# A change to a kernel

A Trainium2 kernel in raw Bass. Each change is traced through the code before it is run; then its result is given, and at the end why.

## The inputs

From the reference program:

~~~python
D_MODEL = 1024
BATCH = 1
SEQ = 1024
DEPTH = 1
GRID_W = 64
CTX_LEN = 256
CHUNK = 128
GMLP_HEADS = 4
GMLP_W = D_MODEL // 2
GMLP_DH = GMLP_W // GMLP_HEADS
MLSTM_HEADS = 4
MLSTM_W = D_MODEL // 2
MLSTM_DH = MLSTM_W // MLSTM_HEADS
D_MIX = GMLP_W + MLSTM_W
CONV_W = 3
N_EXPERTS = 16
EC_FACTOR = 2
D_EXPERT = 2 * D_MODEL
EPS = 1e-6
U_COL = 0
VG_COL = GMLP_W
Q_COL = 2 * GMLP_W
O_COL = Q_COL + MLSTM_W
K_COL = O_COL + MLSTM_W
PROJ_W = K_COL + 2 * MLSTM_W + 4 * MLSTM_HEADS
kernel_name = 'hybrid_gmlp_mlstm_expert_choice_dit_block'
_drawn_inputs = setup_inputs
def setup_inputs(seed: int = 0) -> dict:
    key = jax.random.key(seed)
    ks = jax.random.split(key, 22)
    nrm = lambda k, shape, s: jax.random.normal(k, shape, jnp.float32) * s
    f_bias = jnp.linspace(3.0, 6.0, MLSTM_HEADS, dtype=jnp.float32)
    return {
        'x': nrm(ks[0], (BATCH, SEQ, D_MODEL), 1.0),
        'c': nrm(ks[1], (BATCH, D_MODEL), 1.0),
        'ctx': nrm(ks[2], (BATCH, CTX_LEN, D_MODEL), 1.0),
        'c_ctx': nrm(ks[3], (D_MODEL,), 1.0),
        'w_mod': nrm(ks[4], (DEPTH, D_MODEL, 6 * D_MODEL), 0.5 * D_MODEL ** -0.5),
        'b_mod': nrm(ks[5], (DEPTH, 6 * D_MODEL), 0.02),
        'norm_mix_g': 1.0 + nrm(ks[6], (DEPTH, D_MODEL), 0.02),
        'w_in': nrm(ks[7], (DEPTH, D_MODEL, PROJ_W), D_MODEL ** -0.5),
        'conv_q': nrm(ks[8], (DEPTH, CONV_W, MLSTM_W), CONV_W ** -0.5),
        'conv_k': nrm(ks[9], (DEPTH, CONV_W, MLSTM_W), CONV_W ** -0.5),
        'b_igate': nrm(ks[10], (DEPTH, 2, MLSTM_HEADS), 0.1),
        'b_fgate': f_bias + nrm(ks[11], (DEPTH, 2, MLSTM_HEADS), 0.1),
        'gmlp_ws': nrm(ks[12], (DEPTH, GMLP_HEADS, CHUNK, CHUNK), CHUNK ** -0.5),
        'gmlp_bs': 1.0 + nrm(ks[13], (DEPTH, GMLP_HEADS, CHUNK), 0.02),
        'mlstm_norm_g': 1.0 + nrm(ks[14], (DEPTH, MLSTM_W), 0.02),
        'w_out': nrm(ks[15], (DEPTH, D_MIX, D_MODEL), D_MIX ** -0.5),
        'norm_ffn_g': 1.0 + nrm(ks[16], (DEPTH, D_MODEL), 0.02),
        'w_router': nrm(ks[17], (DEPTH, D_MODEL, N_EXPERTS), D_MODEL ** -0.5),
        'w_gate_e': nrm(ks[18], (DEPTH, N_EXPERTS, D_MODEL, D_EXPERT), D_MODEL ** -0.5),
        'w_up_e': nrm(ks[19], (DEPTH, N_EXPERTS, D_MODEL, D_EXPERT), D_MODEL ** -0.5),
        'w_down_e': nrm(ks[20], (DEPTH, N_EXPERTS, D_EXPERT, D_MODEL), D_EXPERT ** -0.5),
        'final_g': 1.0 + nrm(ks[21], (D_MODEL,), 0.02),
    }
def setup_inputs(seed=0):
    import zlib
    import numpy as np
    out = dict(_drawn_inputs(seed))
    spreads = {}
    factors = {'ctx': 16.374,
     'norm_mix_g': 7.75,
     'b_igate': 64.0,
     'gmlp_bs': 8.0,
     'mlstm_norm_g': 8.0,
     'norm_ffn_g': 8.0,
     'final_g': 7.372}
    for name, (base, spread) in spreads.items():
        noise = np.random.default_rng([zlib.crc32(name.encode()), seed]).standard_normal(out[name].shape)
        drawn = base * np.exp(spread * noise) if base else spread * noise
        out[name] = jnp.asarray(drawn.astype(out[name].dtype))
    for name, factor in factors.items():
        out[name] = (out[name] * factor).astype(out[name].dtype)
    return out
~~~

## The kernel

This version passes the check below. Parts that the changes do not touch are left out, as marked.

~~~python
import math
import concourse.bass as bass
from contextlib import ExitStack
from concourse import mybir
ALU = mybir.AluOpType
ACT = mybir.ActivationFunctionType
AX = mybir.AxisListType
F32 = mybir.dt.float32
F32R = mybir.dt.float32r
BF16 = mybir.dt.bfloat16
U32 = mybir.dt.uint32
P = 128
# ... lines 13 to 15 left out
def hybrid_block(nc, x, c, ctx, c_ctx, w_mod, b_mod, norm_mix_g, w_in, conv_q, conv_k, b_igate, b_fgate,
                 gmlp_ws, gmlp_bs, mlstm_norm_g, w_out, norm_ffn_g, w_router, w_gate_e, w_up_e,
                 w_down_e, final_g, out, ffn_in, stream, modrows):
    D = x.shape[2]
    T = x.shape[1]
    TC = ctx.shape[1]
    KT = D // P
    NT = T // P
    NTC = TC // P
    NE = w_router.shape[2]
    CAP = 2 * T // NE
    H = gmlp_ws.shape[1]
    W = H * P
    DE = w_gate_e.shape[3]
    ROWS = 32 + H
    TA = TC + T
    V1 = P + 1
    R64 = 2 * H * NT
    LOG_INV_SCALE = 0.5 * math.log(P)
    assert CAP == P and W == 512 and D == 1024 and H == 4 and R64 == 64 and NTC == 2
# ... lines 36 to 42 left out
    MOD_A = 2 * D // W
    MOD_B = 6 * D // W - MOD_A
    MOD_ORDER = [0, 2, 1, 3]
    MBQ = KT // 2
    HW = W // 2
    HP = [K0, K0 + HW, V0, V0 + HW, W, W + HW, 0, HW, Q0, Q0 + HW, O0, O0 + HW]
    HALF = 512
    NH2 = T // HALF
    GROUPS = [("g", h, 0, 0) for h in range(NH2)] + [("k", ct, h, 0) for ct in range(2) for h in range(NH2)]
# ... lines 52 to 66 stand in the diff
    XR = 4
    X2 = 3
    MSLOT = 2
    ESLOT = 4
    GUC = DE // W
    DK = KT * W // D
# ... lines 73 to 79 stand in the diff
        KB = 1024
        SMALL, G2R, RA, HT, YG, KTR, VTR, QVR, YMR, TAIL, TOP = (
            0, 2816, 6912, 39680, 105216, 121600, 137984, 158624, 175008, 191392, 212856)
        HS, SR, KN, WK = HT, HT + 16 * KB, HT + 32 * KB, HT + 48 * KB
        def at(off, name, shape, dt=F32):
            return nc.alloc_sbuf_tensor_at(name, shape, dt, offset=BASE + off)
        def region(a, b):
            top = [a]
            def take(name, shape, dt=F32):
                off = top[0]
                size = math.prod(shape[1:]) * (2 if dt == BF16 else 4)
                top[0] = off + (size + 31) // 32 * 32
                assert top[0] <= b, (name, top[0], b)
                return at(off, name, shape, dt)
            return take
# ... lines 95 to 108 left out
        floorc = sm("floorc", [P, 1])
        identb = sm("identb", [P, P], BF16)
        gbias = sm("gbias", [P, 1])
        g2row = at(G2R, "g2row", [P, D])
        vecs = at(G2R, "vecs", [P, P])
        wsraw = at(G2R + 512, "wsraw", [P, H, P])
        wsT = at(G2R, "wsT", [P, H, P])
        bsb = at(G2R + 2 * KB, "bsb", [P, H, P])
        bdm = at(G2R, "bdm", [P, H, P], F32R)
        bdf = at(G2R + 2 * KB, "bdf", [P, H, P], F32R)
# ... lines 119 to 124 stand in the diff
        hTh = at(HT + 32 * KB, "hTh", [P, KT, T], F32R)
        hcr = at(YG, "hcr", [P, KT, TC])
        hcl = at(YG, "hcl", [P, KT, TC], F32R)
        hch = at(YG + 8 * KB, "hch", [P, KT, TC], F32R)
        moda = [at(o, f"moda{n}", [P, KT, W]) for n, o in enumerate((HT + 32 * KB, HT + 48 * KB, KTR, QVR))]
        wgr = at(VTR, "wgr", [P, KT, P])
        wgl = at(VTR, "wgl", [P, KT, P], F32R)
        wgh = at(VTR + 4 * KB, "wgh", [P, KT, P], F32R)
        mrow = at(VTR + 8 * KB, "mrow", [2, MOD_A, W])
        xs = [at(o + i % 4 * 4 * KB, f"xs{i}", [P, D]) for i, o in enumerate([YMR] * 4 + [RA + 16 * KB] * 4)]
        ygT = at(YG, "ygT", [P, H, T])
        kT = at(KTR, "kT", [P, H, T])
        vt = at(VTR, "vt", [P, NTC + NT, H, V1])
        qT = at(QVR, "qT", [P, H, T])
        vg = at(QVR, "vg", [P, NT, W])
        ymT = at(YMR, "ymT", [P, H, T])
        ygTl = at(YG, "ygTl", [P, H, T], F32R)
        ygTh = at(RA + 16 * KB, "ygTh", [P, H, T], F32R)
        ymTl = at(YMR, "ymTl", [P, H, T], F32R)
        ymTh = [at(VTR + ((NTC + n) * H * V1 * 4 + 31) // 32 * 32, f"ymTh{n}", [P, H, P], F32R) for n in range(NT)]
        wor = [at(o, f"wor{n}", [P, KT, W]) for n, o in enumerate((RA, KTR))]
        wol = [at(o, f"wol{n}", [P, KT, W], F32R) for n, o in enumerate((RA, KTR))]
        woh = [at(o, f"woh{n}", [P, KT, W], F32R) for n, o in enumerate((KN, SR))]
        mbw = at(YMR, "mbw", [P, 3, 2, W])
        macc = at(YMR + 12 * KB, "macc", [P, 2, W])
# ... lines 150 to 152 left out
        rI = rq("rI", [R64, P])
        rF = rq("rF", [R64, P])
        rN = rq("rN", [R64, P])
        rB = rq("rB", [R64, P])
        rM = rq("rM", [R64, P])
        rE = rq("rE", [R64, P])
        rW = rq("rW", [R64, P])
        rX = rq("rX", [R64, P])
        tM = rq("tM", [R64, P])
        tX = rq("tX", [R64, P])
        ci, cw = gi[:, 0:TC], gi[:, TC:2 * TC]
# ... lines 164 to 168 left out
        knc = at(TAIL, "knc", [P, NTC, H, P])
        vwc = at(TAIL + 4 * KB, "vwc", [P, NTC, H, V1])
        sel = at(TAIL, "sel", [P, 2 * NT, P], F32R)
        state = tl("state", [P, 2, H, V1])
        cols = tl("cols", [P, 3 * R64 + NTC * ROWS])
        maskb = tl("maskb", [P, 2, H, P], BF16)
        xM = tl("xM", [P, P], F32R)
        xF = tl("xF", [P, P], F32R)
# ... lines 177 to 180 left out
        decb = tl("decb", [P, R64])
        den = tl("den", [P, 2, 3, H])
        onesel = tl("onesel", [P, MOD_B, MOD_B])
# ... lines 184 to 189 left out
        nmc = tl("nmc", [ROWS, 1])
        mpc = tl("mpc", [R64, 1])
        nmend = tl("nmend", [R64, 1])
# ... lines 193 to 245 left out
        ps = es.enter_context(nc.psum_tensor("ps", [P, 8, 512], F32))
# ... lines 247 to 256 left out
        mod_in = [sem(f"mod_in{i}") for i in range(MOD_A)]
        hp_in = [sem(f"hp_in{i}") for i in range(2)]
        hp_hi = sem("hp_hi")
        hp_lo = sem("hp_lo")
# ... lines 261 to 284 left out
        pj_free = sem("pj_free")
# ... lines 286 to 290 left out
        row_dve = sem("row_dve")
        row_act = sem("row_act")
# ... lines 293 to 351 left out
        e_in = [sem(f"e_in{i}") for i in range(ESLOT)]
# ... lines 353 to 379 left out
            def link(ins):
                n[0] += 1
                ins.then_inc(s, 1)
                eng.wait_ge(s, n[0])
# ... lines 384 to 393 left out
        VROW = {}
# ... lines 395 to 409 left out
        ORDER = [chunk(s) for s in range(NT, NS)]
# ... lines 411 to 434 left out
        def _(pool):
# ... lines 436 to 461 left out
            for t in range(XS, NTC + NT):
                pool.wait_ge(xt_ready, t - XS + 1)
                pool.dma_start(xs[t % XS][:], xf[(t - NTC) * P:(t - NTC + 1) * P, :]).then_inc(x_in[t % XS], 16)
# ... lines 465 to 473 left out
            pool.wait_ge(xt_ready, NTC + NT)
            pool.wait_ge(mod_in[MOD_A - 1], 16)
# ... lines 476 to 485 left out
            pool.wait_ge(pj_done, GAT["gc", 0, 0] + 1)
            pool.memset(vt[:, :, :, P:V1], 1.0).then_inc(consts_in, 1)
            for q in range(3, MOD_B * MBQ):
                mod_load(q)
            pool.wait_ge(modb_done, MOD_B - 1)
# ... lines 491 to 493 left out
            pool.dma_start(modrows.rearrange("a (i n) -> (a i) n", n=W), macc[0:MOD_B, 0, :]).then_inc(modrows_out, 16)
            pool.wait_ge(cols_ready, 1)
            pool.wait_ge(pj_free, GAT["v", NT - 1, 1] + 1)
            for s in range(NSU):
# ... lines 498 to 500 left out
                else:
                    pool.wait_ge(pj_done, len(GROUPS))
                w = col("W", d, c0).unsqueeze(2).to_broadcast([P, H, V1])
                pool.tensor_tensor(vw[:, s % 2], vt[:, NTC + c0], w, ALU.mult).then_inc(vw_done, 1)
# ... lines 505 to 561 left out
        def _(sp):
            def half_piece(i):
                if i >= 2:
                    sp.wait_ge(pj_done, HP_LAST[i - 2] + 1)
                sp.dma_start(hpr[i % 2][:], win[:, :, HP[i]:HP[i] + HW]).then_inc(hp_in[i % 2], 16)
# ... lines 567 to 578 left out
            sp.wait_ge(pj_free, NH2)
# ... lines 580 to 589 left out
            sp.wait_ge(pj_done, HP_LAST[len(HP) - 2] + 1)
# ... lines 591 to 595 left out
            def load(e, m):
# ... lines 597 to 604 left out
                sp.dma_start(dst, src).then_inc(e_in[m % ESLOT], 16)
            for m in range(EC):
                if m < ESLOT:
                    sp.wait_ge(op_done, NT + 1)
                else:
                    sp.wait_ge(lo_done, 2 * (m - ESLOT + 1))
                load(0, m)
            with sp.Fori(1, NE) as e:
                for m in range(EC):
                    sp.wait_ge(lo_done, e * (2 * EC) + 2 * (m - ESLOT + 1))
                    load(e, m)
            sp.wait_ge(lo_done, 2 * EC * (NE - 1) + 2 * (EC - 2))
# ... lines 617 to 624 left out
        def _(act):
# ... lines 626 to 640 left out
            def token_square(t):
# ... lines 642 to 645 left out
                act.activation(stat[:, 1, t:t + 1], stat[:, 0, t:t + 1], ACT.Sqrt, bias=epsc[:],
                               scale=1.0 / D).then_inc(ss_ready, 1)
            def norm_copy(t):
# ... lines 649 to 651 left out
                act.activation(dst, ps[:, tbank(t), :].rearrange("p (k t) -> p k t", k=hk), ACT.Copy).then_inc(xt_free_a, 1)
            def gates_high():
                act.wait_ge(gates_in, 8 * 16)
                act.activation(wgh[:], wgr[:], ACT.Copy).then_inc(hp_hi, 1)
            def piece_high(i):
                act.wait_ge(hp_in[i % 2], 16 * (i // 2 + 1))
                act.activation(hph[i % 2][:], hpr[i % 2][:], ACT.Copy).then_inc(hp_hi, 1)
            for what in HEAD_ACT:
                if what == "g":
                    gates_high()
                elif what == "w":
                    piece_high(0)
                else:
                    {"t": token_square, "e": norm_copy}[what[0]](int(what[1:]))
            for k in range(KT):
                act.wait_ge(h_mod, k + 1 if k < KT // 2 else k + 1 + KT // 2)
                act.activation(hTh[:, k], hTr[:, k], ACT.Copy).then_inc(h_hi, 1)
            act.wait_ge(h_mod, 2 * KT)
            act.activation(hch[:], hcr[:], ACT.Copy).then_inc(h_hi, 1)
            act.wait_ge(ws_t, 1)
            act.activation(wsT[:], ps[:, 6, :].rearrange("p (h q) -> p h q", h=H), ACT.Copy).then_inc(wsT_ready, 1)
            def take(g, dst, src, f=ACT.Copy):
                act.wait_ge(pj_done, g + 1)
                act.activation(dst, src, f).then_inc(pj_free, 1)
            def take_gates(g, a, n):
                act.wait_ge(pj_done, g + 1)
                act.activation(gi[:, a:a + n], ps[0:ROWS, pbank(g), 0:n], ACT.Identity, bias=gbias[0:ROWS, :])
                act.activation(gf[:, a:a + n], ps[64:64 + ROWS, pbank(g), 0:n], ACT.Identity,
                               bias=gbias[64:64 + ROWS, :]).then_inc(pj_free, 1)
            def take_raw(kind, ct):
                for h in range(NH2):
                    g = GAT[kind, ct, h]
                    take(g, raw[:, 1 + h * HALF:1 + (h + 1) * HALF], ps[:, pbank(g), :])
            def take_rawc(ct):
                g = GAT["kc", ct, 0]
                take(g, rawc[:, 1:1 + TC], ps[:, pbank(g), 0:TC])
# ... lines 688 to 694 left out
            piece_high(1)
# ... lines 696 to 698 left out
            take_gates(GAT["gc", 0, 0], 0, TC)
# ... lines 700 to 702 left out
            act.wait_ge(row_dve, 1)
            act.activation(rN[:], rN[:], ACT.Exp)
            link(act.activation(cn, cn, ACT.Exp))
            act.activation(rN[:], rN[:], ACT.Ln, bias=1.0)
            act.activation(cn, cn, ACT.Ln, bias=1.0).then_inc(row_act, 1)
# ... lines 708 to 711 left out
            piece_high(2)
# ... lines 713 to 719 left out
            silu_k(3)
            act.wait_ge(conv_done, 7)
            take_rawc(3)
            silu_kc(2)
            act.wait_ge(conv_done, 8)
# ... lines 725 to 762 stand in the diff
                    take(g, ygT[:, ct, h * HALF:(h + 1) * HALF], ps[:, pbank(g), :], ACT.Gelu_apprx_tanh)
                if ct == 0:
                    act.wait_ge(vgstat_ready, 1)
                    act.activation(rsd[:, :, 0], mvg[:, :, 1], ACT.Sqrt, bias=epsc[:]).then_inc(vgroot_ready, 1)
                    piece_high(7)
                if ct == 2:
                    piece_high(8)
            piece_high(9)
            act.wait_ge(s_free, NT)
            for ct in range(H):
# ... lines 773 to 775 left out
                if ct == 2:
                    piece_high(10)
# ... lines 778 to 782 left out
            for ct in range(H):
                for h in range(NH2):
                    g = GAT["o", ct, h]
                    act.wait_ge(pj_done, g + 1)
                    half_o = ymT[:, ct, h * HALF:(h + 1) * HALF]
                    link(act.activation(half_o, ps[:, pbank(g), :], ACT.Sigmoid))
                    act.activation(half_o, half_o, ACT.Copy,
                                   scale=vcol[:, VROW["mlstm_g"] + ct:VROW["mlstm_g"] + ct + 1]).then_inc(pj_free, 1)
                if ct == 0:
                    piece_high(11)
            def out_high(i):
                n, k = WO_TURN[i]
                if i in (0, 2):
                    act.wait_ge(hp_in[n], 16 * (len(HP) // 2 + 1))
                act.activation(woh[n][:, k:k + 2], wor[n][:, k:k + 2], ACT.Copy).then_inc(wo_hi, 1)
            def head_roots(i):
                act.wait_ge(hstat_ready, i + 1)
                for c1 in ROOTS[i]:
                    last = act.activation(rsd[:, c1], mv[:, c1, :, 1], ACT.Sqrt, bias=epsc[:])
                last.then_inc(hroot_ready, 1)
            def head_scale(n):
                act.wait_ge(hscale_ready, n // 4 + 1)
                for h in range(H):
                    last = act.activation(hs[:, ORDER[n], h], hs[:, ORDER[n], h], ACT.Identity,
                                          scale=rsd[:, ORDER[n], h:h + 1], bias=mv[:, ORDER[n], h, 0:1])
                last.then_inc(hn_ready, 1)
            def gated_high(n):
                act.wait_ge(ym_ready, n + 1)
                act.activation(ymTh[ORDER[n]][:], ymT[:, :, ORDER[n] * P:(ORDER[n] + 1) * P], ACT.Copy).then_inc(ym_hi, 1)
            act.wait_ge(cols_ready, 1)
            for s in range(NS + 1):
                if s < NS:
# ... lines 815 to 819 left out
                    for h in range(H):
                        last = act.activation(et[:, s % 2, h], ps[:, 2, h * P:(h + 1) * P], ACT.Exp,
                                              bias=ub[:, h:h + 1])
                    last.then_inc(e_done, 1)
                    if s < NT:
                        act.wait_ge(qk_done, s + 1)
                        act.activation(sS[:, c0], ps[:, 1, :].rearrange("p (h t) -> p h t", h=H),
                                       ACT.Copy).then_inc(sk_c, 1)
                        act.wait_ge(kt_t, s + 1)
                        act.activation(kn[:, c0], ps[:, 0, :].rearrange("p (h d) -> p h d", h=H),
                                       ACT.Copy).then_inc(sk_c, 1)
# ... lines 831 to 838 left out
                if s > NT:
# ... lines 840 to 842 left out
                    for h in range(H):
                        last = act.activation(htmp[:, s % 2, h], num_view(h // 2, s - 1)[:, h % 2, 0:P], ACT.Copy,
                                              scale=den[:, (s - 1) % 2, 2, h:h + 1])
                    last.then_inc(h_scaled, 1)
                if 1 <= s <= H:
                    act.activation(ygTh[:, s - 1], ygT[:, s - 1], ACT.Copy).then_inc(yg_hi, 1)
# ... lines 849 to 869 left out
            def feature_copy(t):
# ... lines 871 to 873 left out
                act.activation(h2T[:, t % 2], two(6, 8).rearrange("p (k t) -> p k t", k=KT),
                               ACT.Copy).then_inc(h2_c, 1)
            def stream_square(t):
# ... lines 877 to 881 left out
                act.activation(stat[:, 1, t:t + 1], stat[:, 0, t:t + 1], ACT.Sqrt, bias=epsc[:],
                               scale=1.0 / D).then_inc(ss2_ready, 1)
# ... lines 884 to 906 left out
            act.activation(eaff[:], eaff[:], ACT.Exp).then_inc(ex_done, 1)
            def features_high(e, r):
                act.wait_ge(xe_t, 2 * e + r + 1)
                hk = KT // 2
                act.activation(xeh[:, r * hk:(r + 1) * hk], ps[:, fbank(e, r), :].rearrange("p (k t) -> p k t", k=hk),
                               ACT.Copy).then_inc(xeh_done, 1)
            def split_high(e, m, first):
                if m % 2 == 0:
                    pm = m // 2
                    act.wait_ge(e_in[pm % ESLOT], e * (16 * EC // ESLOT) + 16 * (pm // ESLOT + 1))
                if not first or m >= 4:
                    act.wait_ge(mm_done, e * (2 * EC) + m - 3)
                act.activation(whv[m % 4], eview(m), ACT.Copy).then_inc(hi_done, 1)
            def final_root(t):
# ... lines 921 to 924 left out
                act.activation(stat[:, 1, t:t + 1], stat[:, 0, t:t + 1], ACT.Sqrt, bias=epsc[:],
                               scale=1.0 / D).then_inc(froot_ready, 1)
            def expert(e, first, last):
                for m in range(2 * EC):
# ... lines 929 to 932 left out
                    if m % 4 == 3 and 7 <= m < 4 * GUC + 4:
                        q = (m - 7) // 4
                        act.wait_ge(mm_done, e * (2 * EC) + 4 * q + 4)
# ... lines 936 to 938 left out
                    if m % 4 == 1 and 9 <= m < 4 * GUC + 6:
                        q = (m - 9) // 4
                        act.wait_ge(hid_t, e * GUC + q + 1)
                        act.activation(hidh[:, 4 * q:4 * q + 4], ps[:, 4, :].rearrange("p (k t) -> p k t", k=4),
                                       ACT.Copy).then_inc(hidh_done, 1)
# ... lines 944 to 961 left out
            act.activation(lastst[:, 2, 0:1], lastst[:, 1, 0:1], ACT.Sqrt, bias=epsc[:],
                           scale=1.0 / D).then_inc(tok_root, 1)
        @block.tensor
        def _(pe):
# ... lines 966 to 997 left out
            def keep_clock(bank, stationary, moving, n):
                for _ in range(n):
# ... lines 1000 to 1003 left out
            def operands(g, k):
                kind, i, h, p = GROUPS[g]
                wr_h, wr_l = hph[p % 2], hpl[p % 2]
                if kind == "g":
                    s = slice(i * HALF, (i + 1) * HALF)
                    return wgh[:, k], wgl[:, k], hTh[:, k, s], hTl[:, k, s]
                if kind == "gc":
                    return wgh[:, k], wgl[:, k], hch[:, k], hcl[:, k]
                if kind == "vc":
                    s = slice(i * P, (i + 1) * P)
# ... lines 1014 to 1019 stand in the diff
                    return wr_h[:, k, ct], wr_l[:, k, ct], hch[:, k], hcl[:, k]
# ... lines 1021 to 1027 stand in the diff
                pe.wait_ge(h_lo, k + 1)
                for g in range(WAVE):
                    last = mm3(pout(g), *operands(g, k), k == 0, k == KT - 1)
                    if k == KT - 1:
                        last.then_inc(pj_done, 1)
                if k == 0:
# ... lines 1034 to 1037 left out
                if k == 5:
                    pe.wait_ge(ws_in, 16)
                    pe.wait_ge(moda_ready, 4)
                    for h in range(H):
                        last = pe.transpose(ps[:, 6, h * P:(h + 1) * P], wsraw[:, h], ident[:])
                    last.then_inc(ws_t, 1)
# ... lines 1044 to 1050 stand in the diff
                last.then_inc(pj_done, 1)
            def mod_reduce(i):
                pe.wait_ge(macc_ready, i + 1)
                if i == 0:
                    pe.wait_ge(consts_in, 2)
                mm(ps[0:MOD_B, 7, :], onesel[:, i, :], macc[:, i % 2, :], i == 0, i == MOD_B - 1).then_inc(modb_done, 1)
            def chain_ends():
                pe.wait_ge(row_dve, 2)
                pe.wait_ge(wsT_ready, 1)
                pe.transpose(ps[0:1, 6, 0:R64], mxc[:, 0:1], ident[0:R64, 0:R64])
                pe.transpose(ps[0:1, 6, R64:2 * R64], mxc[:, 1:2], ident[0:R64, 0:R64])
                pe.transpose(ps[0:1, 6, 2 * R64:2 * R64 + ROWS], mcc[:, 0:1], ident[0:ROWS, 0:ROWS])
                pe.transpose(ps[0:1, 6, 2 * R64 + ROWS:2 * R64 + 2 * ROWS], mcc[:, 1:2],
                             ident[0:ROWS, 0:ROWS]).then_inc(row_pe, 1)
            def chain_back():
                pe.wait_ge(row_dve, 3)
                pe.wait_ge(row_act, 2)
                mm(ps[:, 6, 256:256 + R64], ones[0:1, :], decn[:].rearrange("p g c -> p (g c)"), True, True)
                mm(ps[0:R64, 6, 400:401], mprow_n, ones[0:1, 0:1], True, True).then_inc(row_pe, 1)
            mprow_n = mpn[:].rearrange("p g c -> p (g c)")
            def row_columns():
                pe.wait_ge(row_act, 3)
                for n, t in enumerate((rI, rW, rE)):
                    pe.transpose(ps[:, 6, n * R64:(n + 1) * R64], t[:], ident[0:R64, 0:R64])
                for n in range(NTC):
                    last = pe.transpose(ps[:, 6, 3 * R64 + n * ROWS:3 * R64 + (n + 1) * ROWS],
                                        cw[:, n * P:(n + 1) * P], ident[0:ROWS, 0:ROWS])
                last.then_inc(row_pe, 1)
            def ctx_keys():
                pe.wait_ge(k_ready, 2 * H)
                for n in range(NTC):
# ... lines 1082 to 1084 left out
            def ctx_state(d):
                pe.wait_ge(ckt_c, NTC)
# ... lines 1087 to 1089 left out
                for h in range(H):
                    for n in range(NTC):
                        last = mm(ps[:, 4 + h // 2, h % 2 * V1:(h % 2 + 1) * V1], knc[:, n, h], vwc[:, n, h],
                                  n == 0, n == NTC - 1)
                last.then_inc(cst_done, 1)
            for g in range(WAVE, GAT["q", 0, 0]):
                group(g)
                if g == 13:
# ... lines 1098 to 1126 stand in the diff
            pe.wait_ge(cols_ready, 1)
            for n in range(NT):
                if n >= 2:
                    pe.wait_ge(s_free, n - 1)
                for h in range(H):
                    last = mm(ps[:, 6 + n % 2, h * P:(h + 1) * P], vg[:, n, h * P:(h + 1) * P], wsT[:, h], True, True)
                last.then_inc(s_done, 1)
            for g in range(GAT["q", 0, 0], len(GROUPS)):
# ... lines 1135 to 1156 left out
            def back(s):
# ... lines 1158 to 1170 left out
                for h in range(H):
                    o = num_view(h // 2, s)[:, h % 2, :]
                    mm(o, et[:, s % 2, h], vt[:, NTC + c0, h], True, False)
# ... lines 1174 to 1189 left out
            pe.wait_ge(pj_free, len(GROUPS))
# ... lines 1191 to 1209 left out
            def weights_low(n, k):
                pe.wait_ge(wo_lo, WO_TURN.index((n, k // 2 * 2)) + 1)
# ... lines 1212 to 1313 left out
            def expert(e, first, last_one):
                for m in range(2 * EC):
                    if m < 2:
                        pe.wait_ge(xel_done, 2 * e + m + 1)
                    pe.wait_ge(hi_done, e * (2 * EC) + m + 1)
                    pm, hf = m // 2, m % 2
                    if pm < 2 * GUC:
# ... lines 1321 to 1330 left out
                        pe.wait_ge(lo_done, e * (2 * EC) + m + 1)
# ... lines 1332 to 1334 left out
                    else:
# ... lines 1336 to 1345 left out
                        pe.wait_ge(lo_done, e * (2 * EC) + m + 1)
# ... lines 1347 to 1372 left out
        def _(dve):
# ... lines 1374 to 1386 left out
            def gates_low():
                dve.wait_ge(hp_hi, 1)
                dve.tensor_tensor(wgl[:], wgr[:], wgh[:].bitcast(F32), ALU.subtract).then_inc(hp_lo, 1)
# ... lines 1390 to 1392 left out
            def mod_bias(n):
                nc4 = W // P
                a = MOD_ORDER[n] * nc4
                bias = vcol[:, VROW["b_mod"] + a:VROW["b_mod"] + a + nc4].unsqueeze(2).to_broadcast([P, nc4, 2])
# ... lines 1397 to 1406 left out
            def piece_low(i):
                dve.wait_ge(hp_hi, i + 2)
                dve.tensor_tensor(hpl[i % 2][:], hpr[i % 2][:], hph[i % 2][:].bitcast(F32),
                                  ALU.subtract).then_inc(hp_lo, 1)
# ... lines 1411 to 1420 left out
            dve.wait_ge(xt_free_a, NTC + NT)
            dve.wait_ge(xt_free_v, NTC + NT)
# ... lines 1423 to 1425 left out
            def h_low(k):
                dve.wait_ge(h_hi, k + 1)
                dve.tensor_tensor(hTl[:, k], hTr[:, k], hTh[:, k].bitcast(F32), ALU.subtract).then_inc(h_lo, 1)
# ... lines 1429 to 1457 left out
            def mod_partial(i):
                if i >= 2:
                    dve.wait_ge(modb_done, i - 1)
                for j in range(MBQ):
                    q = MBQ * i + j
                    dve.wait_ge(x_in[q % 3], 16 * (XS_TURNS[q % 3] + q // 3 + 1))
                    for r in range(2):
                        k = 2 * j + r
                        if k == 0:
                            last = dve.tensor_scalar(macc[:, i % 2], mbw[:, q % 3, r], scol[:, k, 0:1], None, ALU.mult)
                        else:
                            last = dve.scalar_tensor_tensor(out=macc[:, i % 2], in0=mbw[:, q % 3, r],
                                                            scalar=scol[:, k, 0:1], in1=macc[:, i % 2],
                                                            op0=ALU.mult, op1=ALU.add)
                        if r == 0:
                            link(last)
                    last.then_inc(mb_done, 1)
                    dve.wait_ge(mb_done, q + 1)
                dve.nop().then_inc(macc_ready, 1)
# ... lines 1477 to 1484 left out
            def conv_k(ct):
                dve.wait_ge(pj_free, GAT["k", ct, NH2 - 1] + 1)
                conv(kT[:, ct], raw, T, VROW["conv_k"], ct).then_inc(conv_done, 1)
            def conv_kc(ct):
                dve.wait_ge(pj_free, GAT["kc", ct, 0] + 1)
# ... lines 1490 to 1497 left out
            dve.wait_ge(pj_free, GAT["gc", 0, 0] + 1)
            dve.scalar_tensor_tensor(out=rN[:], in0=rF[:], scalar=-1.0, in1=rF[:], op0=ALU.mult, op1=ALU.min)
            link(dve.scalar_tensor_tensor(out=cn, in0=cfg, scalar=-1.0, in1=cfg, op0=ALU.mult, op1=ALU.min))
            dve.nop().then_inc(row_dve, 1)
            conv_kc(0)
            conv_kc(1)
            dve.wait_ge(row_act, 1)
# ... lines 1505 to 1519 left out
            link(dve.tensor_reduce(mcc[:, 0:1], ci, AX.X, ALU.max))
            link(dve.tensor_scalar(mcc[:, 0:1], mcc[:, 0:1], 0.0, None, ALU.max))
            dve.tensor_scalar(nmc[:], mcc[:, 0:1], -1.0, None, ALU.mult)
            dve.tensor_reduce(mxc[:, 0:1], rI[:], AX.X, ALU.max)
            for d, e in ((0, P - 1), (1, 0)):
                last = dve.tensor_copy(mxc[32 * d:32 * d + 32, 1:2], rB[32 * d:32 * d + 32, e:e + 1])
            link(last)
            dve.nop().then_inc(row_dve, 1)
            conv_k(2)
            piece_low(2)
# ... lines 1530 to 1534 left out
            for d in range(2):
                g = slice(H * d, H * d + H)
                a = 2 * R64 + 32 * d
                dve.tensor_copy(sc1[:, g, 0], ps[0:1, 6, a:a + H])
                dve.tensor_copy(sc0[:, g, 1], ps[0:1, 6, a + ROWS:a + ROWS + H])
                mxr, blr = ends(32 * d), ends(R64 + 32 * d)
# ... lines 1541 to 1557 left out
            dve.nop().then_inc(row_dve, 1)
            conv_kc(2)
            conv_kc(3)
            mod_partial(0)
            dve.wait_ge(row_pe, 2)
            dve.tensor_copy(decb[:], ps[:, 6, 256:256 + R64])
            link(dve.tensor_copy(mpc[:], ps[0:R64, 6, 400:401]))
            for d in range(2):
                last = dve.tensor_tensor_scan(d32(rM, d), d32(rI, d), d32(rI, d), mpc[32 * d:32 * d + 32, 0:1],
                                              ALU.max, ALU.max)
            link(last)
            for d, e in ((0, P - 1), (1, 0)):
                r = slice(32 * d, 32 * d + 32)
                dve.tensor_scalar(nmend[r], rM[r, e:e + 1], -1.0, None, ALU.mult)
            link(dve.tensor_tensor(rB[:], rB[:], rM[:], ALU.add))
            dve.nop().then_inc(row_dve, 1)
            mod_partial(1)
            piece_low(3)
            dve.wait_ge(row_act, 3)
            dve.scalar_tensor_tensor(out=tM[:], in0=rM[:], scalar=-1.0, in1=xM[0:R64, :].bitcast(F32),
                                     op0=ALU.mult, op1=ALU.subtract)
            dve.tensor_tensor(tX[:], rX[:], xF[0:R64, :].bitcast(F32), ALU.subtract).then_inc(row_dve, 1)
# ... lines 1580 to 1585 stand in the diff
                    last = dve.tensor_tensor(vwc[:, n], vt[:, n], w, ALU.mult)
                last.then_inc(cvw_done, 1)
            def ctx_close(d):
                dve.wait_ge(cst_done, d + 1)
                for b in range(2):
                    last = dve.tensor_copy(state[:, d, 2 * b:2 * b + 2], num_view(b))
                last.then_inc(cst_ready, 1)
            dve.wait_ge(cols_ready, 1)
# ... lines 1594 to 1617 stand in the diff
            dve.wait_ge(vgroot_ready, 1)
            link(dve.reciprocal(rsd[:, :, 0], rsd[:, :, 0]))
            for n in range(NT):
                last = dve.tensor_scalar(vg[:, n, :], vg[:, n, :], mvg[:, n, 0:1], rsd[:, n, 0:1],
                                         ALU.subtract, ALU.mult)
            last.then_inc(vln_ready, 1)
            piece_low(8)
            dve.wait_ge(modb_done, MOD_B)
            dve.wait_ge(bs_in, 32)
            dve.tensor_tensor(macc[0:MOD_B, 0, :], ps[0:MOD_B, 7, :], macc[0:MOD_B, 0, :], ALU.add).then_inc(modb_ready, 1)
            dve.wait_ge(pj_free, GAT["u", H - 1, NH2 - 1] + 1)
            for n in range(NT):
# ... lines 1630 to 1634 left out
                if n == 5:
                    piece_low(9)
            for ct in range(H):
                dve.wait_ge(pj_free, GAT["q", ct, NH2 - 1] + 1)
                conv(qT[:, ct], raw, T, VROW["conv_q"], ct).then_inc(conv_done, 1)
                if ct == 2:
                    piece_low(10)
            dve.wait_ge(conv_done, 3 * H)
            dve.wait_ge(row_act, 4)
            for dst, src in ((bdm, xM), (bdf, xF)):
# ... lines 1645 to 1648 left out
            piece_low(11)
# ... lines 1650 to 1842 left out
            def weighted(e, loop):
# ... lines 1844 to 1847 left out
                dve.wait_ge(mm_done, e * (2 * EC) + 2 * EC)
# ... lines 1849 to 1853 left out
            def split_low(e, m):
                dve.wait_ge(hi_done, e * (2 * EC) + m + 1)
# ... lines 1856 to 1906 left out
            dve.wait_ge(mm_done, 2 * EC * NE)
# ... lines 1908 to 1945 left out
~~~

## The check

Each version is built for the chip and then run in the instruction-level simulator with its race detector on. The run must end, and the outputs must be finite and agree with the reference within bounds. A version can fail by a data race, a semaphore race, a deadlock, NaN or inf, wrong values, a read of memory that it has not written, or a refusal by the build. The simulator fills memory that was never written with NaN and refuses most reads of bytes that still belong to an earlier tile. The race detector takes semaphore waits and drains, with what follows from them, as order. Queue order serves between TensorE's matmuls and transposes, except in the row-tile case below; on another engine it does not order a compute instruction's write after an earlier compute instruction's read, whatever the distance. It also counts as data races, when nothing orders them, two engines on one PSUM bank and 32-partition quadrant, reads included; two matmuls from different row tiles of one tiling mode into one bank and quadrant; and two Pool instructions in which different Q7 cores both read or both write the same 16 partitions, the cores being counted from each operand's start partition. A wait on an engine's compute instruction covers its earlier compute instructions. Most reads of SBUF or PSUM bytes last written under another tensor's name are refused, padding included.

## Change 1, to the kernel above

~~~diff
--- before.py
+++ after.py
@@ -52,15 +52,20 @@
     WAVE = len(GROUPS)
     GROUPS += [("gc", 0, 0, 0)] + [("kc", ct, 0, 0) for ct in range(2)]
     GROUPS += [("k", ct, h, 1) for ct in (2, 3) for h in range(NH2)] + [("kc", ct, 0, 1) for ct in (2, 3)]
-    for hf in range(2):
-        GROUPS += [("vc", n, hf, 2 + hf) for n in range(NTC)] + [("v", n, hf, 2 + hf) for n in range(NT)]
-    for hf in range(2):
-        GROUPS += [("vg", n, hf, 4 + hf) for n in range(NT)]
+    BOTH = {"v": 5, "vg": 4}
+    for kind, first in (("v", 2), ("vg", 4)):
+        for hf in (0, 2, 1):
+            if kind == "v" and hf != 2:
+                GROUPS += [("vc", n, hf, first + hf) for n in range(NTC)]
+            tiles = range(BOTH[kind]) if hf == 2 else range(BOTH[kind], NT)
+            GROUPS += [(kind, n, hf, first + hf % 2) for n in tiles]
     for kind, first in (("u", 6), ("q", 8), ("o", 10)):
         GROUPS += [(kind, ct, h, first + ct // 2) for ct in range(H) for h in range(NH2)]
     GAT = {g[0:3]: n for n, g in enumerate(GROUPS)}
-    HP_FIRST = [min(n for n, g in enumerate(GROUPS) if g[3] == i) for i in range(len(HP))]
-    HP_LAST = [max(n for n, g in enumerate(GROUPS) if g[3] == i) for i in range(len(HP))]
+    def pieces(g):
+        return (g[3], g[3] + 1) if g[0] in BOTH and g[2] == 2 else (g[3],)
+    HP_FIRST = [min(n for n, g in enumerate(GROUPS) if i in pieces(g)) for i in range(len(HP))]
+    HP_LAST = [max(n for n, g in enumerate(GROUPS) if i in pieces(g)) for i in range(len(HP))]
     def pbank(g):
         return g if g < WAVE else (g - WAVE) % 4
     XS = 8
@@ -73,7 +78,7 @@
     DC = DE // P // DK
     EC = 2 * GUC + DC
     EARLY = 3
-    assert EC % ESLOT == 0 and MOD_A == 4 and MOD_B == 8 and WAVE == 6
+    assert BOTH == {"v": 5, "vg": 4} and EC % ESLOT == 0 and MOD_A == 4 and MOD_B == 8 and WAVE == 6
     es = ExitStack()
     with es:
         BASE = 16512
@@ -119,6 +124,7 @@
         hpr = [at(RA + i * 16 * KB, f"hpr{i}", [P, KT, HW]) for i in range(2)]
         hpl = [at(RA + i * 16 * KB, f"hpl{i}", [P, KT, HW], F32R) for i in range(2)]
         hph = [at(RA + i * 16 * KB + 8 * KB, f"hph{i}", [P, KT, HW], F32R) for i in range(2)]
+        hpb = at(RA, "hpb", [P, 2, 2, KT, HW], F32R)
         ring = at(RA, "ring", [P, MSLOT, KT, W])
         hTr = at(HT, "hTr", [P, KT, T])
         hTl = at(HT, "hTl", [P, KT, T], F32R)
@@ -725,38 +731,59 @@
             silu_kc(3)
             act.wait_ge(row_dve, 3)
             act.activation(decn[:], decn[:], ACT.Exp).then_inc(row_act, 1)
+            def take_vc(n, hf):
+                g = GAT["vc", n, hf]
+                take(g, vt[:, n, 2 * hf:2 * hf + 2, 0:P], ps[:, pbank(g), 0:HW].rearrange("p (h d) -> p h d", h=2))
             def take_v(n, hf):
-                g = GAT[("vc", n, hf) if n < NTC else ("v", n - NTC, hf)]
-                take(g, vt[:, n, 2 * hf:2 * hf + 2, 0:P], ps[:, pbank(g), 0:HW].rearrange("p (h d) -> p h d", h=2))
-            for n in range(NTC + NT):
-                take_v(n, 0)
-                if n == 3:
-                    piece_high(3)
-                if n == 4:
-                    act.wait_ge(row_dve, 4)
-                    act.activation(rW[:], rI[:], ACT.Exp, bias=nmend[:])
-                    act.activation(cw, ci, ACT.Exp, bias=nmc[:])
-                    act.activation(rE[:], rB[:], ACT.Exp, scale=-1.0, bias=floorc[0:R64, :])
-                    link(act.activation(rX[:], rM[:], ACT.Exp, scale=-1.0, bias=mpc[:]))
-                    act.activation(xM[0:R64, :], rM[:], ACT.Copy, scale=-1.0)
-                    act.activation(xF[0:R64, :], rX[:], ACT.Copy).then_inc(row_act, 1)
-                if n == 7:
-                    act.wait_ge(row_dve, 5)
-                    act.activation(xM[R64:P, :], tM[:], ACT.Copy)
-                    act.activation(xF[R64:P, :], tX[:], ACT.Copy).then_inc(row_act, 1)
+                g = GAT["v", n, hf]
+                h0, nh = (0, H) if hf == 2 else (2 * hf, 2)
+                take(g, vt[:, NTC + n, h0:h0 + nh, 0:P],
+                     ps[:, pbank(g), 0:nh * P].rearrange("p (h d) -> p h d", h=nh))
+            def take_vg(n, hf):
+                g = GAT["vg", n, hf]
+                a, w = (0, W) if hf == 2 else (hf * HW, HW)
+                take(g, vg[:, n, a:a + w], ps[:, pbank(g), 0:w], ACT.Gelu_apprx_tanh)
+            for n in range(NTC):
+                take_vc(n, 0)
+            take_v(5, 0)
+            piece_high(3)
+            take_v(6, 0)
+            take_v(7, 0)
+            act.wait_ge(row_dve, 4)
+            act.activation(rW[:], rI[:], ACT.Exp, bias=nmend[:])
+            act.activation(cw, ci, ACT.Exp, bias=nmc[:])
+            act.activation(rE[:], rB[:], ACT.Exp, scale=-1.0, bias=floorc[0:R64, :])
+            link(act.activation(rX[:], rM[:], ACT.Exp, scale=-1.0, bias=mpc[:]))
+            act.activation(xM[0:R64, :], rM[:], ACT.Copy, scale=-1.0)
+            act.activation(xF[0:R64, :], rX[:], ACT.Copy).then_inc(row_act, 1)
+            take_v(0, 2)
+            take_v(1, 2)
+            act.wait_ge(row_dve, 5)
+            act.activation(xM[R64:P, :], tM[:], ACT.Copy)
+            act.activation(xF[R64:P, :], tX[:], ACT.Copy).then_inc(row_act, 1)
+            take_v(2, 2)
             for n in range(NTC):
                 act.wait_ge(ckt_t, NTC)
                 act.activation(knc[:, n], ps[:, 4 + n, :].rearrange("p (h d) -> p h d", h=H), ACT.Copy).then_inc(ckt_c, 1)
-            for n in range(NTC + NT):
+            take_v(3, 2)
+            take_v(4, 2)
+            for n in range(NTC):
+                take_vc(n, 1)
+            piece_high(4)
+            for n in range(5, NT):
                 take_v(n, 1)
-                if n == 3:
-                    piece_high(4)
-            for hf in range(2):
-                for n in range(NT):
-                    g = GAT["vg", n, hf]
-                    take(g, vg[:, n, hf * HW:(hf + 1) * HW], ps[:, pbank(g), 0:HW], ACT.Gelu_apprx_tanh)
-                    if n == 3:
-                        piece_high(5 + hf)
+            take_vg(4, 0)
+            take_vg(5, 0)
+            piece_high(5)
+            take_vg(6, 0)
+            take_vg(7, 0)
+            for n in range(4):
+                take_vg(n, 2)
+            take_vg(4, 1)
+            take_vg(5, 1)
+            piece_high(6)
+            take_vg(6, 1)
+            take_vg(7, 1)
             for ct in range(H):
                 for h in range(NH2):
                     g = GAT["u", ct, h]
@@ -1014,6 +1041,8 @@
                     return hch[:, k, s], hcl[:, k, s], wr_h[:, k], wr_l[:, k]
                 if kind in ("v", "vg"):
                     s = slice(i * P, (i + 1) * P)
+                    if h == 2:
+                        return hTh[:, k, s], hTl[:, k, s], hpb[:, :, 1, k], hpb[:, :, 0, k]
                     return hTh[:, k, s], hTl[:, k, s], wr_h[:, k], wr_l[:, k]
                 ct = slice(i % 2 * P, (i % 2 + 1) * P)
                 if kind == "kc":
@@ -1021,7 +1050,9 @@
                 s = slice(h * HALF, (h + 1) * HALF)
                 return wr_h[:, k, ct], wr_l[:, k, ct], hTh[:, k, s], hTl[:, k, s]
             def pout(g):
-                kind = GROUPS[g][0]
+                kind, _, h, _ = GROUPS[g]
+                if kind in BOTH and h == 2:
+                    return ps[:, pbank(g), :].rearrange("p (a n) -> p a n", a=2)
                 return ps[:, pbank(g), 0:TC] if kind in ("gc", "kc", "vc", "v", "vg") else ps[:, pbank(g), :]
             pe.wait_ge(hp_lo, 2)
             for k in range(KT):
@@ -1044,7 +1075,7 @@
             pe.wait_ge(h_lo, KT + 1)
             def group(g):
                 if g in HP_FIRST:
-                    pe.wait_ge(hp_lo, GROUPS[g][3] + 2)
+                    pe.wait_ge(hp_lo, HP_FIRST.index(g) + 2)
                 pe.wait_ge(pj_free, g - WAVE + 1 if g < WAVE + 4 else g - 3)
                 for k in range(KT):
                     last = mm3(pout(g), *operands(g, k), k == 0, k == KT - 1)
@@ -1098,29 +1129,27 @@
                     chain_ends()
                 if g == 16:
                     chain_back()
-                if g == 20:
+                if g == GAT["v", 0, 2]:
                     mod_reduce(0)
-                if g == 22:
+                    row_columns()
+                if g == GAT["v", 1, 2]:
                     mod_reduce(1)
-                if g == 21:
-                    row_columns()
-                if g == 22:
                     ctx_keys()
-                if g == 25:
+                if g == GAT["v", 3, 2]:
                     mod_reduce(2)
-                if g == 29:
+                if g == GAT["vc", 1, 1]:
+                    mod_reduce(3)
+                if g == GAT["v", NT - 1, 1]:
                     ctx_state(0)
-                if g == 30:
-                    mod_reduce(3)
-                if g == 33:
+                if g == GAT["vg", 5, 0]:
                     ctx_state(1)
-                if g == 36:
+                if g == GAT["vg", 1, 2]:
                     mod_reduce(4)
-                if g == 44:
+                if g == GAT["vg", 4, 1]:
                     mod_reduce(5)
-                if g == 52:
+                if g == GAT["u", 0, 1]:
                     mod_reduce(6)
-                if g == 54:
+                if g == GAT["u", 1, 1]:
                     mod_reduce(7)
             pe.wait_ge(vln_ready, 1)
             pe.wait_ge(modb_ready, 1)
@@ -1580,6 +1609,7 @@
             dve.wait_ge(row_pe, 3)
             dve.tensor_copy(cols[:], ps[:, 6, 0:3 * R64 + NTC * ROWS]).then_inc(cols_ready, 1)
             mod_partial(2)
+            mod_partial(3)
             def ctx_weigh(d):
                 for n in range(NTC):
                     w = ctx_col(d, n).unsqueeze(2).to_broadcast([P, H, V1])
@@ -1594,24 +1624,23 @@
             dve.wait_ge(consts_in, 3)
             dve.wait_ge(pj_free, GAT["vc", NTC - 1, 1] + 1)
             ctx_weigh(0)
-            mod_partial(3)
             piece_low(4)
             ctx_close(0)
             ctx_weigh(1)
+            ctx_close(1)
+            piece_low(5)
             mod_partial(4)
-            ctx_close(1)
             dve.memset(raw[:, 0:1], 0.0)
             link(dve.memset(raw[:, T + 1:T + 2], 0.0))
             mod_partial(5)
-            piece_low(5)
             mod_partial(6)
             for n in range(NT):
-                dve.wait_ge(pj_free, GAT["vg", n, 1] + 1)
+                dve.wait_ge(pj_free, GAT["vg", n, 2 if n < BOTH["vg"] else 1] + 1)
                 link(dve.bn_stats(bns[:, n, 0, :], vg[:, n, :]))
                 last = dve.bn_aggr(mvg[:, n, :], bns[:, n, 0, :])
                 if n == NT - 1:
                     last.then_inc(vgstat_ready, 1)
-                if n == 4:
+                if n == 5:
                     piece_low(6)
             mod_partial(7)
             piece_low(7)
~~~

### Trace

1. The hunks, in order.
 - GROUPS: `v` and `vg` gain half-index 2 groups that cover both halves. `pieces`, HP_FIRST and HP_LAST are redefined.
 - The assert also pins `BOTH`.
 - A new SBUF name `hpb` is placed at RA, [P, 2, 2, KT, HW] F32R.
 - ScalarE: the takes are reordered, and `take_vc`, `take_v` and `take_vg` are split (vt, vg, pj_free, row_act, knc).
 - `operands`: the half-2 case reads `hpb`.
 - `pout`: a whole bank is given as [P, 2, 256].
 - `group`: the hp_lo wait is indexed through HP_FIRST.
 - TensorE: the side jobs move to named groups (banks 4 to 7).
 - VectorE: mod_partial(3), ctx_close(1), piece_low(5) and piece_low(6) move, and the vg wait changes.

2. Group numbers. `g` and the first `k` groups are 0..5, so WAVE = 6. `gc` is 6, `kc` 7 and 8, `k` 9..12 and `kc` 13 and 14.
 - `v` part: vc half 0 is 15, 16. v5..v7 half 0 are 17..19. v0..v4 half 2 are 20..24. vc half 1 is 25, 26. v5..v7 half 1 are 27..29.
 - `vg` part: vg4..vg7 half 0 are 30..33. vg0..vg3 half 2 are 34..37. vg4..vg7 half 1 are 38..41.
 - `u` starts at 42, `q` at 50 and `o` at 58, for 66 in all.
 - Pieces: piece 2 covers 15..24, piece 3 covers 20..29, piece 4 covers 30..37 and piece 5 covers 34..41.
 - Assert: BOTH holds v 5 and vg 4, so it passes.

3. Does ScalarE release in group order? `pj_free` is a count, so the takes must follow the numbers. They run vc0, vc1 (15, 16), v5 (17), v6, v7 (18, 19), v0..v2 (20..22), v3, v4 (23, 24), vc half 1 (25, 26), v5..7 half 1 (27..29), vg4..7 (30..33), vg0..3 (34..37), vg4..7 (38..41), then `u`. The order is identical. Widths also agree: half 2 takes nh = 4 heads from 512 columns, and the others take 256.

4. Are piece slots overwritten too soon? SP waits `pj_done, HP_LAST[i - 2] + 1`. Piece 4 waits 25, after group 24, the last user of slot 0 for piece 2. Piece 5 waits 30, after group 29. Piece 6 waits 38 and piece 7 waits 42. Each covers the double-slot groups, because `pieces` counts them for both indices.

5. Are the hp_lo counts right? HP_FIRST.index(20) = 3 gives hp_lo >= 5; 30 gives 6; 34 gives 7; 42 gives 8. The low split of piece i is increment i + 2, since the gates give the first. Group 20 therefore waits for pieces 2 and 3 both to be split. This closes.

6. Is there a cycle in groups 17..26? ScalarE takes 17, then runs piece_high(3), whose load waits only pj_done 15. VectorE raises row_dve 4 before piece_low(3), which then needs hp_hi 5. TensorE at group 20 needs hp_lo 5 and pj_free 17, both reachable. `row_columns` after 20 needs row_act 3, which follows take 19 and row_dve 4. VectorE's cols copy needs row_pe 3. mod_partial(2) needs modb_done 1 (after 20), and mod_partial(3) needs modb_done 2 (after 21). mod_reduce(3) after 26 needs macc_ready 4, and VectorE reaches that before its pj_free 27 wait. No cycle.

7. Later jobs.
 - ctx_state(0) after 29 needs ctx_weigh(0), which waits pj_free 27. ctx_state(1) after 31 needs ctx_weigh(1).
 - piece_low(5) needs piece_high(5), issued after take 31, and group 34 waits on it.
 - mod_partial(4) needs modb_done 3, and mod_reduce(4) after 35 needs macc_ready 5.
 - mod_partial(5) needs modb_done 4 and mod_partial(6) needs 5.
 - piece_low(6) at n = 5 waits pj_free 40 and hp_hi 8, given after take 39. Group 42 waits on it, and 40 and 41 do not.
 - mod_partial(7) needs modb_done 6 (after 38). mod_reduce(6) after 43 and mod_reduce(7) after 45 then follow.
 - The printed waits all close.

8. PSUM. `pbank` is (g - 6) % 4, banks 0..3, with the wait `pj_free` >= g - 3, so group 24 waits for take 20 on bank 2. A half-2 output is 512 fp32 columns, one bank exactly; the Trainium skill's PSUM page sets one bank as the limit of a matmul output. The moving operand is [P, 2, 256], with dim 0 the partition step and the 16 KiB slot step a free step, which is legal. Bank 6 and 7 jobs keep their semaphores.

9. Are the addresses of `hpb` right? The slot stride is 2 * 8 * 256 * 4 = 16384 bytes, and the low/high stride is 8192. `hpb[:, :, 1, k]` lands on `hph[0]` and `hph[1]`, which lie at RA + i * 16 KB + 8 KB. `hpb[:, :, 0, k]` lands on `hpl[0]` and `hpl[1]`. The arithmetic would be exact: columns 0..255 from piece 2 and 256..511 from piece 3, as HP lists V0 and V0 + HW.

10. Who writes those bytes under the name `hpb`? The new line is `hpb = at(RA, "hpb", [P, 2, 2, KT, HW], F32R)`, and `at` calls `alloc_sbuf_tensor_at`, so it is a separate tensor, not a view of `hph` or `hpl`.
 - The high halves are written by `act.activation(hph[i % 2][:], hpr[i % 2][:], ACT.Copy)`, under hph0 or hph1.
 - The low halves are written by `dve.tensor_tensor(hpl[i % 2][:], ...)`, under hpl0 or hpl1.
 - The diff adds no write to `hpb`; its only uses are the two reads in `operands`.
 - The check refuses most reads of bytes last written under another tensor's name, whatever the synchronisation.

11. Could the passing code already read across names, which would make that rule loose? In the printed lines each alias is read under the name that wrote it. `wgl` is produced from `wgr` and `wgh`, each written under its own name. `hTl` is written as `hTl` and read as `hTl`. `ymTh` is a list of tensors, each written and read by its own handle. The `piece_low` read uses `hpr` before `hpl` replaces those bytes. `whv` and `eview` are defined in left-out lines, so nothing rests on them. No printed line reads across names, so the rule applies to `hpb` as stated.

12. When is it met? Group 20, at k = 0, is the first to take `if h == 2`. Groups 15..19 still read `hph` and `hpl` by name. Nothing earlier fails by steps 3 to 8, and the read in group 20 occurs on every schedule.

13. Weighing. The waits, slot reuse, bank use and release order all close. The remaining fault is certain: TensorE's first both-halves matmul reads through `hpb`, whose bytes were last written as hpl0, hph0, hpl1 and hph1. The forecast is a refused read of memory that holds other tensors' data. The residual doubt is whether the name tracking applies to two handles laid at one address in exactly this way.

Verdict before the run: it reads memory that it has not written, or goes out of bounds (chance of passing: 10 in 100).

### Result

The version read memory that it had not written, or went out of bounds.

~~~text
RuntimeError: Attempt to read data for sbuf tensor hpb_76 (id: 33) accessed memory that's potentially conflicting with
  - hph0_74 (line 90, 
~~~

## Trying a fix

Step 10 found this: `hpb_76` (id 33) is the separate name at RA, and `hph0_74` is the name that wrote its high half; the message is cut after "line 90,". Writers and readers need one tensor, so `hph` and `hpl` become slices of `hpb`.

~~~diff
--- before.py
+++ after.py
@@ -123,7 +123,7 @@
         bdf = at(G2R + 2 * KB, "bdf", [P, H, P], F32R)
         hpr = [at(RA + i * 16 * KB, f"hpr{i}", [P, KT, HW]) for i in range(2)]
-        hpl = [at(RA + i * 16 * KB, f"hpl{i}", [P, KT, HW], F32R) for i in range(2)]
-        hph = [at(RA + i * 16 * KB + 8 * KB, f"hph{i}", [P, KT, HW], F32R) for i in range(2)]
         hpb = at(RA, "hpb", [P, 2, 2, KT, HW], F32R)
+        hpl = [hpb[:, i, 0] for i in range(2)]
+        hph = [hpb[:, i, 1] for i in range(2)]
         ring = at(RA, "ring", [P, MSLOT, KT, W])
         hTr = at(HT, "hTr", [P, KT, T])
@@ -662,5 +662,5 @@
             def piece_high(i):
                 act.wait_ge(hp_in[i % 2], 16 * (i // 2 + 1))
-                act.activation(hph[i % 2][:], hpr[i % 2][:], ACT.Copy).then_inc(hp_hi, 1)
+                act.activation(hph[i % 2], hpr[i % 2][:], ACT.Copy).then_inc(hp_hi, 1)
             for what in HEAD_ACT:
                 if what == "g":
@@ -1436,5 +1436,5 @@
             def piece_low(i):
                 dve.wait_ge(hp_hi, i + 2)
-                dve.tensor_tensor(hpl[i % 2][:], hpr[i % 2][:], hph[i % 2][:].bitcast(F32),
+                dve.tensor_tensor(hpl[i % 2], hpr[i % 2][:], hph[i % 2].bitcast(F32),
                                   ALU.subtract).then_inc(hp_lo, 1)
             dve.wait_ge(consts_in, 1)
~~~

Both splits now write `hpb` at the old addresses, and every weight read uses that name. Loads through `hpr` replace only their slot's low half; `hTr` and `hTl` already pass with partial replacement, as `h_low` reads `hTr` slice by slice. Groups 20 and 34 wait for both slots. The risks are a left-out use of `hph` or `hpl` that needs a tensor handle, and a later fault that the refusal hid. Neither outweighs the closed waits. Chance of passing: 83 in 100.

The patched version passed the check.

The pass confirms the naming fault and that the new order holds; it was not run on a chip. Addresses, data and waits stay as in the failing version, so the patch only quiets the check. It gives up no overlap and no part of the change. "every weight read uses that name" is false: kinds `g` and `gc` read `wgh` and `wgl`.

## Why change 1 failed

The rule is the check's own: most reads of bytes last written under another tensor's name are refused. Before the change `operands` read the pieces through `hph` and `hpl`, the names that the splits wrote. The slices keep those addresses, and group 20 already waits for both splits. By that arithmetic and those waits a chip would read the intended bytes; only the checker objects. That is not run on a chip.

The trace in hindsight. The forecast was right, and by the real cause. Step 10 decided it, and the message names its tensors. Step 12 placed the first such read at group 20 from the code; the printed part of the message names no group. The group numbers, piece ranges, `hp_lo` counts and byte strides recount as given. The result settles the doubt left in step 13: name tracking does apply to two handles laid at one address. The pass of the patched version, which keeps the new order, agrees with the closings of steps 3 to 8. Steps 4, 6 and 7 leaned on code only partly printed, such as the bodies of `ctx_keys` and `ctx_state` and SP's calls of `half_piece`.

To carry over. When a change lays a new tensor with `alloc_sbuf_tensor_at` over existing buffers so that one operand spans them, check that the writers use that same tensor or views of it; for most reads, matching addresses and waits do not satisfy this checker.
